# A change to a kernel

A Trainium2 kernel in raw Bass. Each change is traced through the code before it is run; then its result is given, and at the end why.

## The inputs

From the reference program:

~~~python
D_MODEL = 1024
BATCH = 1
SEQ = 256
DEPTH = 2
N_MIXERS = 2
MLA_HEADS = 8
MLA_Q_RANK = 384
MLA_KV_RANK = 256
MLA_NOPE_DIM = 128
MLA_ROPE_DIM = 64
MLA_V_DIM = 128
ROPE_THETA = 10000.0
MOBA_HEADS = 8
MOBA_HEAD_DIM = D_MODEL // MOBA_HEADS
MOBA_BLOCK = 256
MOBA_TOP_K = 3
REL_BUCKETS = 32
REL_MAX_DISTANCE = 1024
D_FF = 4 * D_MODEL
Q_BLOCK = 128
RMS_EPS = 1e-6
N_MLA_LAYERS = (DEPTH + 1) // 2
N_MOBA_LAYERS = DEPTH // 2
N_A_LAYERS = DEPTH // 2
N_B_LAYERS = DEPTH - N_A_LAYERS
HEAD_DIM = 128
GDN_HEADS = D_MODEL // HEAD_DIM
GDN_DK = HEAD_DIM
GDN_DV = HEAD_DIM
GDN_WIDTH = GDN_HEADS * HEAD_DIM
CONV_K = 4
CHUNK = 64
FOX_HEADS = D_MODEL // HEAD_DIM
FOX_WIDTH = FOX_HEADS * HEAD_DIM
EPS = 1e-6
_drawn_inputs = setup_inputs
def setup_inputs(seed=0):
    out = dict(first_inputs(seed))
    for name, value in second_inputs(seed + 1).items():
        if name != "x":
            out[name + "_2"] = value
    return out
def setup_inputs(seed=0):
    import zlib
    import numpy as np
    out = dict(_drawn_inputs(seed))
    spreads = {}
    factors = {'mla_q_a_norm': 3.972,
     'mla_q_nope_norm': 4.613,
     'mla_q_rope_norm': 7.641,
     'mla_k_nope_norm': 5.677,
     'mla_k_rope_norm': 7.695,
     'moba_q_norm': 8.0,
     'moba_k_norm': 8.0,
     'kv_k_norm_2': 6.261,
     'fox_q_norm_2': 8.0,
     'fox_post_norm_2': 2.824}
    for name, (base, spread) in spreads.items():
        noise = np.random.default_rng([zlib.crc32(name.encode()), seed]).standard_normal(out[name].shape)
        drawn = base * np.exp(spread * noise) if base else spread * noise
        out[name] = __import__('jax').numpy.asarray(drawn.astype(out[name].dtype))
    for name, factor in factors.items():
        out[name] = (out[name] * factor).astype(out[name].dtype)
    return out
~~~

## The kernel

This version passes the check below. Parts that the changes do not touch are left out, as marked.

~~~python
import numpy as np
import concourse.bass as bass
import concourse.mybir as mybir
from contextlib import ExitStack
F32 = mybir.dt.float32
F32R = mybir.dt.float32r
BF16 = mybir.dt.bfloat16
I32 = mybir.dt.int32
ALU = mybir.AluOpType
ACT = mybir.ActivationFunctionType
AX = mybir.AxisListType.X
T = 256
# ... lines 13 to 27 left out
CST = {"ident": (0, 128), "mask": (128, 384), "tri": (512, 128), "ones": (640, 128), "tb": (768, 1)}
# ... lines 29 to 33 left out
def bc(ap, dim, n):
    shape = list(ap.shape)
    shape[dim] = n
    return ap.broadcast_to(shape)
# ... lines 38 to 44 left out
    def step(self, ins):
        self.n += 1
        ins.then_inc(self.own, 1)
        return self.n
    def settle(self, n=None):
        self.wait_ge(self.own, self.n if n is None else n)
# ... lines 51 to 99 left out
def bass_two_blocks(nc, A, out):
    ctx = ExitStack()
    with ctx:
# ... lines 103 to 130 left out
        pint = sb("pint", [128, 384])
# ... lines 132 to 135 left out
        P = [ctx.enter_context(nc.psum_tensor(f"ps{i}", [128, 512], F32)) for i in range(8)]
# ... lines 137 to 139 left out
        def K(name):
            a, w = CST[name]
            return cst[:, a:a + w]
# ... lines 143 to 148 left out
        ident = K("ident")
        posT = st[:, 1020:1022].bitcast(I32)
        pqi = pint[:, 0:256].bitcast(I32)
        pki = pint[:, 256:320].bitcast(I32)
        tab = pint[:, 320:352]
        tabs = pint[:, 352:384]
# ... lines 155 to 173 left out
        s_pos, s_cos, s_tb, s_ind, s_bm, s_bs, s_lm = (sem(n) for n in ("s_pos", "s_cos", "s_tb", "s_ind", "s_bm", "s_bs", "s_lm"))
# ... lines 175 to 180 left out
        (s_gx, s_ga, s_gg, s_beta, s_cm, s_cum, s_pre, s_acc, s_cv, s_sl, s_k2, s_st, s_sst, s_lnr, s_rw, s_rwt, s_rT,
         s_rb, s_dt, s_ed, s_kq, s_ba, s_sv, s_vt, s_v, s_zs) = (sem("g_" + n) for n in (
             "gx", "ga", "gg", "beta", "cm", "cum", "pre", "acc", "cv", "sl", "k2", "st", "sst", "lnr", "rw", "rwt", "rT",
             "rb", "dt", "ed", "kq", "ba", "sv", "vt", "v", "zs"))
        s_ip, s_ia, s_id, s_il = ([sem(f"g_{n}{g}") for g in range(4)] for n in ("ip", "ia", "id", "il"))
        s_sp, s_sa, s_sd = ([sem(f"g_{n}{g}") for g in range(4)] for n in ("sp", "sa", "sd"))
        s_gsq, s_gn, s_gt, s_gh, s_gl = (sem("g_" + n) for n in ("gsq", "gn", "gt", "gh", "gl"))
        s_fz, s_fzs, s_fx, s_fe, s_lf, s_fc, s_fcn, s_fct, s_cT, s_fb, s_bb, s_og = (sem("f_" + n) for n in (
            "fz", "fzs", "fx", "fe", "lf", "fc", "fcn", "fct", "cT", "fb", "bb", "og"))
        PAIRS = {C0[s_] - 1 for s_ in ("mlp0", "moba", "mlp1", "gdn")} | {C0["fox"] + 1}
        BANKS = {C0[s_] - 1 for s_ in ("fox", "end")}
# ... lines 192 to 196 left out
                QUARTERS += [(c, 0), (c + 1, 0), (c, 2), (c + 1, 2), (c, 1), (c + 1, 1), (c, 3), (c + 1, 3)]
            elif c not in PAIRS | BANKS:
                QUARTERS += [(c, q) for q in range(4)]
        HALVES = {x: i + 1 for i, x in enumerate(x for x in QUARTERS if x[1] % 2 or x[0] in BANKS)}
        def half(c):
            return HALVES[c, 1]
        def full(c):
            return HALVES[c, 3]
        def done_before(stage):
            return full(C0[stage] - 1)
        LO = []
        for c in range(NC):
            own = [x for x in range(c + 1) if (x in ON_POOL) == (c in ON_POOL)]
            LO.append((s_lop if c in ON_POOL else s_lod, len(own)))
        def wv(buf, c):
            n = CHUNKS[c]["a"] * CHUNKS[c]["b"]
            return buf[c % RING][:, 0:n]
        def wk(buf, c):
            return wv(buf, c).rearrange("p (k n) -> p k n", k=CHUNKS[c]["a"])
        A_PROJ, A_KV, A_Q, A_KT, A_QT, A_QPT, A_KPT, A_SQ, A_AT, A_TR, AB = (
            0, 1408, 5504, 7040, 9088, 11136, 12160, 12416, 13440, 16128, 17528)
        projS = view(A_PROJ, 1408, "p (t n) -> p t n", t=2)
        kvtok = view(A_KV, 4096, "p (t h n) -> p t h n", t=2, h=8)
        qtoks = [view(A_Q + 768 * i, 768, "p (a n) -> p a n", a=4) for i in range(2)]
        m_kT = view(A_KT, 2048, "p (h n) -> p h n", h=8)
        m_qT = view(A_QT, 2048, "p (h n) -> p h n", h=8)
        qpT = view(A_QPT, 1024, "p (h n) -> p h n", h=4)
        kpT = view(A_KPT, 256)
        m_sq = [view(A_SQ + 512 * i, 512) for i in range(2)]
        rt = [view(A_TR + 64 * i, 64, "p (t n) -> p t n", t=2) for i in range(6)]
        rope_t = {(nm, j): view(A_TR + 448 + 64 * (4 * n_ + j), 64, "p (t n) -> p t n", t=2)
                  for n_, nm in enumerate(("ropeq", "ropek")) for j in range(4)}
        q_tmp = view(A_TR + 960, 256)
        pr = [[view(A_TR + o_, 128) for o_ in t_] for t_ in ((0, 128), (256, 1272))]
        biasM = view(AB, 3072, "p (h n) -> p h n", h=8)
        IND_MLA, IND_MLP = A_AT + 640, 8192
# ... lines 233 to 239 stand in the diff
                self.Q = [view(a0 + 768 + 384 * i, 384) for i in range(3)]
                self.PT = [view(a0 + 1920 + 384 * i, 384) for i in range(2)]
                self.base = base
        att = {"mla": Att(A_AT, 0), "moba": Att(11024, 8), "fox": Att(11296, 16)}
        V = view(0, 2048, "p (t n) -> p t n", t=2)
        kT = view(2048, 2048, "p (h n) -> p h n", h=8)
        qT = view(4096, 2048, "p (h n) -> p h n", h=8)
        hbuf = {"q": view(6144, 1024, "p (t n) -> p t n", t=2), "k": view(7168, 1024, "p (t n) -> p t n", t=2)}
        sqs = {"moba": [view(8192 + 512 * i, 512) for i in range(2)], "fox": [view(10240 + 512 * i, 512) for i in range(2)]}
        rq = {"moba": view(9216, 16, "p (t h) -> p t h", t=2), "fox": view(11264, 16, "p (t h) -> p t h", t=2)}
        f_zT = view(8192, 2048, "p (h n) -> p h n", h=8)
        bb = [view(13984 + 384 * i, 384) for i in range(4)]
        gz = [view(15520 + 256 * i, 256) for i in range(2)]
        cT_ = view(16032, 256)
        f_rbc = view(16288, 256)
        xh2 = oth[:, :].rearrange("p (k n) -> p k n", k=8)
        xl2 = otl[:, :].rearrange("p (k n) -> p k n", k=8)
        kS = view(0, 2048, "p (h n) -> p h n", h=8)
        qS = view(2048, 2048, "p (h n) -> p h n", h=8)
        BA = view(4096, 6144, "p (h n) -> p h n", h=8)
        Vt = view(10240, 2048, "p (t h n) -> p t h n", t=2, h=8)
        g_z = view(12288, 2048, "p (t n) -> p t n", t=2)
        pre = [view(14336 + 512 * i, 512) for i in range(2)]
        vS = [view(15360 + 1024 * i, 1024, "p (h n) -> p h n", h=4) for i in range(2)]
        acc2 = [view(15360 + 512 * i, 512, "p (m n) -> p m n", m=2) for i in range(4)]
        Dt = [view(17408 + 768 * i, 768) for i in range(2)]
        sqp = [view(18944 + 256 * i, 256) for i in range(4)]
        rT = view(19968, 256)
        g_rbc = view(20224, 256)
        Ya = view(0, 4096, "p (g n) -> p g n", g=8)
        Ub = [view(18944 + 256 * i, 256) for i in range(4)]
        CONV = ["k0", "q0", "k1", "q1", "v0", "v1"]
        SM = {}
        posf, r0, ss0, ssm, ssn, rm, gk = tile_(2), tile_(2), tile_(2), tile_(6), tile_(6), tile_(6), tile_(1)
        RT = {"mla_x": rsq_tiles(2, 5) + [r0], "mla_c": rsq_tiles(6, 5) + [rm]}
        for n_ in ("k0", "k1", "q0", "q1", "q2", "q3"):
# ... lines 276 to 334 left out
        for s_ in ("moba", "fox"):
            for n_ in HEADS[s_]:
                for j in range(2):
                    HT[s_, n_, j] = len(HT) + 1
        HS = {("mla", n_): i + 1 for i, n_ in enumerate(MLA_POST)}
        for s_ in ("moba", "fox"):
            for n_ in HEADS[s_]:
                HS[s_, n_] = len(HS) + 1
# ... lines 343 to 348 left out
        BIAS_IN_MLA = 3
        AFTER = {"mla": "mlp0", "mlp0": "moba", "moba": "mlp1", "mlp1": "gdn", "gdn": "fox", "fox": "end"}
        C_ORDER = (3, 4, 0, 1, 2)
        XSET = {(s_, 0): (xh, xl, g_) for s_, g_ in (("mla", "attn0"), ("mlp0", "mlp0"), ("moba", "attn1"), ("mlp1", "mlp1"),
# ... lines 353 to 365 left out
        def ind_view(q_):
            a = (IND_MLA if q_ < BIAS_IN_MLA else IND_MLP) + 512 * (q_ % 2)
            return view(a, 512).bitcast(BF16).rearrange("p (g q) -> p g q", g=4 if q_ < 8 else 8)
        bank = {}
        def tensor_program(eng):
# ... lines 371 to 378 left out
            def ring(key, sem_, v):
                b = turn[0]
                turn[0] = 4 + (b - 3) % 4
                take(b, sem_, v)
                bank[key] = b
                return b
            def mm(o, l, r, start):
                return eng.matmul(o, l, r, start=start, stop=True, skip_group_check=True)
            def mm3(o, lh, ll, rh, rl, start):
                mm(o, lh, rh, start)
                mm(o, lh, rl, False)
                return mm(o, ll, rh, False)
# ... lines 391 to 396 left out
            def quarter(c, q):
# ... lines 398 to 435 left out
                elif kind == "back":
# ... lines 437 to 443 left out
                    if t == 0:
# ... lines 445 to 450 left out
                        else:
                            L.wait_ge(s_ol, att[stage].base + d["k0"] + 2)
# ... lines 453 to 485 left out
                elif kind == "pw":
# ... lines 487 to 499 left out
                    for k in range(4):
                        kk = 4 * d["hk"] + k
                        x_ready(stage, kk // 2)
                        if mlp_:
                            mm(P[b][:, :], wh[:, k, s], xpair[:, kk, :], kk == 0)
                            tok = mm(P[b][:, 0:256], wl[:, k, s], xh[:, kk, :], False)
                            continue
                        mm(o, wh[:, k, s], h_[:, kk, :], kk == 0 and m % 2 == 0)
                        mm(o, wh[:, k, s], l_[:, kk, :], False)
                        tok = mm(o, wl[:, k, s], h_[:, kk, :], False)
                    if q % 2 == 0:
                        tok = None
                elif kind == "few":
                    n = d["b"]
                    if q == 0:
                        ring(("few", d["i"]), s_fwd, d["i"] + 1)
                    o = P[bank["few", d["i"]]][0:n, 0:256]
                    for k in (2 * q, 2 * q + 1):
# ... lines 518 to 521 left out
                        mm(o, wh[:, k, :], xh[:, k, :], k == 0)
                        mm(o, wh[:, k, :], xl[:, k, :], False)
                        tok = mm(o, wl[:, k, :], xh[:, k, :], False)
# ... lines 525 to 530 left out
            def to(n, q=0):
                while at[0] < len(QUARTERS) and QUARTERS[at[0]] != (n, q):
                    quarter(*QUARTERS[at[0]])
                    at[0] += 1
            def turn_x(stage, j2):
# ... lines 536 to 544 left out
                else:
                    b = ring(("x", stage, j2), s_xlo, 4 * k + j2 + 1)
# ... lines 547 to 551 left out
            def turn_xf(t, j2):
                L.wait_ge(s_res, 2 * RES["gdn"] + 2 * t + j2 // 2 + 1)
                if t == 0:
                    b = ring(("x", "fox", j2), s_xlo, 4 * XROUND["fox"] + j2 + 1)
# ... lines 556 to 562 left out
            def heads_T(stage, n_, j, src, sem_, v):
                L.wait_ge(sem_, v)
                b = ring(("ht", stage, n_, j), s_hc, HT[stage, n_, j])
# ... lines 566 to 569 left out
            def score(stage, j):
                a = att[stage]
                L.wait_ge(s_hc, max(HT[stage, f"q{j // 4}", j // 2 % 2], HT[stage, f"k{j // 4}", j // 2 % 2]))
                b = ring(("sc", stage, j), s_sx, a.base + j + 1)
                for t, (c0, n) in enumerate(((0, 128), (128, 256))):
                    s = slice(128 * t, 128 * t + 128)
                    ins = mm(P[b][:, c0:c0 + n], qT[:, j, s], kT[:, j, 0:n], True)
                ins.then_inc(s_sc, 1)
            def score_pair(i):
# ... lines 579 to 583 left out
                for j in (2 * i, 2 * i + 1):
                    b = ring(("sc", "mla", j), s_sx, a.base + j + 1)
                    for t, (c0, n) in enumerate(tiles):
                        mm(P[b][:, c0:c0 + n], m_qT[:, j, 128 * t:128 * t + 128], m_kT[:, j, 0:n], t == 0)
                for t, (c0, n) in enumerate(tiles):
                    for j in (2 * i, 2 * i + 1):
                        r_ = slice(64 * (j % 2), 64 * (j % 2) + 64)
                        ins = mm(P[bank["sc", "mla", j]][:, c0:c0 + n], qpT[r_, i, 128 * t:128 * t + 128], kpT[r_, 0:n], False)
                        if t == 1:
                            ins.then_inc(s_sc, 1)
            def turn_p(stage, j):
                a = att[stage]
                L.wait_ge(s_dv, a.base + j + 1)
                b = ring(("tn", stage, j), s_pt, a.base + j + 1)
                for n in range(3):
                    ins = tr(P[b][:, 128 * n:128 * n + 128], a.Q[j % 3][:, 128 * n:128 * n + 128])
                ins.then_inc(s_tn, 1)
            def value(stage, j):
                a = att[stage]
                L.wait_ge(s_pt, a.base + j + 1)
                if stage != "mla":
                    L.wait_ge(s_tm, TM[stage, V_OF[stage][j // 4]] + 2)
                b = ring(("vl", stage, j), s_og if stage == "fox" else s_ol, j + 1 if stage == "fox" else a.base + j + 1)
                v = (lambda t: kvtok[:, t, j, 128:256]) if stage == "mla" else (lambda t: V[:, t, 128 * j:128 * j + 128])
                mm(P[b][:, 0:256], v(0), a.PT[j % 2][:, 0:256], True)
                mm(P[b][:, 128:256], v(1), a.PT[j % 2][:, 256:384], False).then_inc(s_vl, 1)
            def across(i):
                stage = ("gdn", "fox")[i]
                r = RT[stage + "_x"][5]
                L.wait_ge(s_rs, RSQ[stage + "_x"] + 1)
                b = ring(("acr", i), s_acd, i + 1)
                for t in range(2):
                    ins = tr(P[b][:, 128 * t:128 * t + 128], bc(r[:, t:t + 1], 1, 128))
                ins.then_inc(s_act_, 1)
            def few_T(i):
                n, buf = ((16, rT), (8, cT_))[i]
                L.wait_ge(s_fwd, i + 1)
                b = ring(("fwt", i), s_fx if i else s_few, 1)
                for t in range(2):
                    ins = eng.transpose(P[b][:, n * t:n * t + n], buf[0:n, 128 * t:128 * t + 128], ident[0:n, 0:n])
                ins.then_inc(s_fwt, 1)
# ... lines 625 to 637 stand in the diff
                L.wait_ge(s_prj_a, 2)
                L.wait_ge(s_prj_d, 2)
                if i:
                    b = bank["c", j] = i - 1
                    take(b, s_pl, i + 1)
                else:
                    b = ring(("c", j), s_pl, i + 1)
                for t in range(2):
                    ins = tr(P[b][:, 128 * t:128 * t + 128], projS[:, t, 128 * j:128 * j + 128])
                ins.then_inc(s_pt_, 1)
            def kpe_T():
                L.wait_ge(s_kpe, 1)
                b = ring("kpe", s_kp, 1)
                for t in range(2):
                    ins = tr(P[b][:, 128 * t:128 * t + 128], kp[:, t, :])
                ins.then_inc(s_kpT, 1)
            def k_T(g, j):
                heads_T("mla", f"k{g}", j, lambda t, i: kvtok[:, t, 4 * g + 2 * j + i, 0:128], s_hn, HN["mla", f"k{g}"])
            def q_T(i):
                heads_T("mla", f"q{i}", 0, lambda t, i_: qtoks[i % 2][:, 2 * t + i_, 0:128], s_hn, HN["mla", f"q{i}"])
            def qp_T(i):
                L.wait_ge(s_qp, i + 1)
                b = ring(("qp", i), s_qpx, i + 1)
                for t in range(2):
                    ins = tr(P[b][:, 128 * t:128 * t + 128], pr[i % 2][t])
                ins.then_inc(s_qpT, 1)
            def qk_T(stage, n_, j):
                src = hbuf[n_[0]]
                if n_[0] == "k":
                    L.wait_ge(s_hn, HN[stage, n_])
                heads_T(stage, n_, j, lambda t, i: src[:, t, 128 * (2 * j + i):128 * (2 * j + i) + 128], s_tm,
                        TM[stage, PX_OF[stage, n_]] + 2)
            def cum_mm():
                L.wait_ge(s_gg, 1)
                b = ring("cum", s_cum, 1)
                for t in range(2):
                    mm(P[b][:, 8 * t:8 * t + 8], K("tri"), gg[:, t, :], True)
                mm(P[b][:, 16:24], K("ones"), gg[:, 0, :], True).then_inc(s_cm, 1)
            def sums(h):
                L.wait_ge(s_k2, h + 1)
                b = ring(("st", h), s_sst, h + 1)
                for qi in range(2):
                    for t in range(2):
                        a = 2 * t + qi
                        ins = mm(P[b][:, a:a + 1], sqp[(2 * h + qi) % 4][:, 128 * t:128 * t + 128], K("ones")[:, 0:1], True)
                ins.then_inc(s_st, 1)
            def rw_T():
                L.wait_ge(s_rw, 1)
                b = ring("rw", s_rT, 1)
# ... lines 687 to 689 left out
            def row_bc(h):
                L.wait_ge(s_idr, 1)
                L.wait_ge(s_rT, 1)
                b = ring(("rb", h), s_ed, h + 1)
                for j in range(2):
                    o = P[b][:, :].rearrange("p (t a n) -> p t a n", t=2, a=2)[:, :, j, :]
                    ins = mm(o, bc(pick[:, h + 8 * j:h + 8 * j + 1], 1, 128), spread[:, :].rearrange("p (t n) -> p t n", t=2), True)
                ins.then_inc(s_rb, 1)
            def kq(h):
                b1 = ring(("kq1", h), s_ba, h + 1)
                b2 = ring(("kq2", h), s_ba, h + 1)
                for j, src in enumerate((kS, qS)):
                    o = P[b1][:, :].rearrange("p (t a n) -> p t a n", t=2, a=2)[:, :, j, :]
                    mm(o, kS[:, h, 0:128], src[:, h, :].rearrange("p (t n) -> p t n", t=2), True)
                    ins = mm(P[b2][:, 128 * j:128 * j + 128], kS[:, h, 128:256], src[:, h, 128:256], True)
                ins.then_inc(s_kq, 1)
            def v_T(g, hp):
                L.wait_ge(s_sv, g + 1)
                b = ring(("vt", g, hp), s_v, 2 * g + hp + 1)
# ... lines 709 to 717 left out
            def inv_c(p):
                L.wait_ge(s_id[2 * p], 1)
                L.wait_ge(s_id[2 * p + 1], 1)
                b = ring(("ic", p), s_id[2 * p], 2)
                for g in (2 * p, 2 * p + 1):
                    Bb = inv_ops(g)[3]
                    for i, s in enumerate(blk4):
                        a = 32 * (g % 2) + 8 * i
                        ins = mm(P[b][:, a:a + 8], Bb[:, s], own8, True)
                    ins.then_inc(s_ip[g], 1)
            def inv_r(p):
                L.wait_ge(s_id[2 * p], 2)
                b = ring(("ir", p), s_id[2 * p + 1], 2)
                mm(P[b][:, :], blk8, inv_ops(2 * p)[2], True).then_inc(s_ip[2 * p], 1)
            def inv_0(g):
                Yf = inv_ops(g)[1].bitcast(F32)
                L.wait_ge(s_id[g], 3)
                b = ring(("i0", g), s_ia[g], 1)
# ... lines 736 to 738 left out
            def inv_w(g, l):
# ... lines 740 to 745 left out
                b = ring(("iw", g, l), s_ia[g], 2 * l - 4)
                for s in blk4:
                    ins = mm(P[b][:, s], Bb[:, s], Xb[:, s], True)
                ins.then_inc(s_ip[g], 1)
            def inv_x(g, l):
                Xb, Yb, Wb, Bb = inv_ops(g)
                L.wait_ge(s_ia[g], 2 * l - 4)
                b = ring(("ix", g, l), s_id[g], l + 1)
                for s in blk4:
                    ins = mm(P[b][:, s], Yb[:, s], Wb[:, s], True)
                ins.then_inc(s_ip[g], 1)
            def inv_v(g, l):
                Xf = inv_ops(g)[0].bitcast(F32)
                L.wait_ge(s_id[g], l + 1)
                b = ring(("iy", g, l), s_ia[g], 2 * l - 3)
# ... lines 761 to 763 left out
            def inv_f(g):
# ... lines 765 to 767 left out
                b = ring(("if", g), s_id[g], 9)
                for i, s in enumerate(blk4):
                    ins = mm(P[b][:, s], BA[:, 2 * g + i // 2, 512 * (i % 2):512 * (i % 2) + 128], Xf[:, s], True)
                ins.then_inc(s_ip[g], 1)
            def inv_t(g):
                Xf = inv_ops(g)[0].bitcast(F32)
                L.wait_ge(s_id[g], 7)
                b = ring(("it", g), s_ia[g], 9)
# ... lines 776 to 778 left out
            def inv_y(g):
# ... lines 780 to 782 left out
                b = ring(("iyy", g), s_id[g], 10)
                for s in blk4:
                    ins = mm(P[b][:, s], Wb[:, s], Yb[:, s], True)
                ins.then_inc(s_ip[g], 1)
            def sol(h, part):
# ... lines 788 to 791 left out
                if part == 0:
                    L.wait_ge(s_id[g], 10)
                    L.wait_ge(s_v, h // 2 + 1)
                    b = ring(("s0", h), s_sa[p], 3 * r_ + 1)
                    ins = mm(P[b][:, 0:128], Y0, Vt[:, 0, h, :], True)
                elif part == 1:
                    L.wait_ge(s_sa[p], 3 * r_ + 1)
                    b = ring(("s1", h), s_sd[p], r_ + 1)
                    ins = mm(P[b][:, 0:128], BA[:, h, 256:384], U[:, 0:128], True)
                elif part == 2:
                    L.wait_ge(s_sd[p], r_ + 1)
                    b = ring(("s2", h), s_sa[p], 3 * r_ + 2)
                    ins = mm(P[b][:, 0:128], Y1, U[:, 128:256], True)
                else:
                    L.wait_ge(s_sa[p], 3 * r_ + 2)
                    b = ring(("s3", h), s_sa[p], 3 * r_ + 3)
                    mm(P[b][:, 0:128], BA[:, h, 128:256], U[:, 0:128], True)
                    mm(P[b][:, 128:256], BA[:, h, 384:512], U[:, 0:128], True)
                    ins = mm(P[b][:, 128:256], BA[:, h, 640:768], U[:, 128:256], False)
                ins.then_inc(s_sp[p], 1)
            def out_T(i):
                L.wait_ge(s_gn, i + 1)
                b = ring(("go", i), s_gl, i + 1)
# ... lines 815 to 818 left out
            def c_mm():
                L.wait_ge(s_lf, 1)
                b = ring("fc", s_fcn, 1)
                mm(P[b][:, 0:8], K("tri"), lf[:, 0, :], True)
                mm(P[b][:, 8:16], K("ones"), lf[:, 0, :], True)
                mm(P[b][:, 8:16], K("tri"), lf[:, 1, :], False).then_inc(s_fc, 1)
            def c_T():
                L.wait_ge(s_fcn, 1)
                b = ring("fcT", s_cT, 1)
# ... lines 828 to 830 left out
            def c_bc(h):
                L.wait_ge(s_cT, 1)
                b = ring(("cb", h), s_bb, h + 1)
                mm(P[b][:, 0:256], bc(pick[:, 16 + h:17 + h], 1, 128), spread[:, :], True).then_inc(s_fb, 1)
# ... lines 835 to 861 left out
            to(9, 2)
            turn_p("mla", 0)
            score_pair(1)
            turn_p("mla", 1)
            value("mla", 0)
            value("mla", 1)
            to(10, 2)
            k_T(1, 0)
            k_T(1, 1)
            to(10, 3)
            q_T(2)
            qp_T(2)
            to(11, 0)
            turn_p("mla", 2)
            q_T(3)
            score_pair(2)
            turn_p("mla", 3)
            qp_T(3)
            value("mla", 2)
            value("mla", 3)
            score_pair(3)
            to(11, 1)
            turn_p("mla", 4)
            turn_p("mla", 5)
            to(12, 0)
            turn_p("mla", 6)
            value("mla", 4)
            value("mla", 5)
            turn_p("mla", 7)
            value("mla", 6)
            value("mla", 7)
            to(14, 0)
            turn_x("mlp0", 0)
            turn_x("mlp0", 1)
            turn_x("mlp0", 2)
            turn_x("mlp0", 3)
            to(18, 0)
# ... lines 899 to 913 stand in the diff
            turn_x("moba", 1)
            to(46, 2)
            turn_x("moba", 2)
            turn_x("moba", 3)
            to(48, 1)
            qk_T("moba", "q0", 0)
            qk_T("moba", "q0", 1)
            to(51, 1)
            qk_T("moba", "k0", 0)
            qk_T("moba", "k0", 1)
            to(51, 2)
            score("moba", 0)
            score("moba", 1)
            score("moba", 2)
            score("moba", 3)
            to(52, 1)
            turn_p("moba", 0)
            turn_p("moba", 1)
            to(52, 3)
            turn_p("moba", 2)
            to(53, 1)
            turn_p("moba", 3)
            to(56, 0)
            value("moba", 0)
            value("moba", 1)
            to(56, 2)
            qk_T("moba", "q1", 0)
            qk_T("moba", "q1", 1)
            to(57, 0)
            qk_T("moba", "k1", 0)
            qk_T("moba", "k1", 1)
            value("moba", 2)
            score("moba", 4)
            score("moba", 5)
            value("moba", 3)
            to(57, 3)
            turn_p("moba", 4)
# ... lines 951 to 1211 left out
        def scalar_program(eng):
# ... lines 1213 to 1270 left out
            def exp(stage, j):
                a = att[stage]
                J = a.base + j
# ... lines 1274 to 1278 left out
                act(Q[:, 0:128], S[:, 0:128], ACT.Exp, bias=ng[:, 0:1], accum_out=su[:, 0:1])
                act(Q[:, 128:384], S[:, 128:384], ACT.Exp, bias=ng[:, 1:2], accum_out=su[:, 1:2]).then_inc(s_ex, 1)
            def divide(stage, j):
# ... lines 1282 to 1284 left out
                L.wait_ge(s_rcp, a.base + j + 1)
                act(Q[:, 0:128], Q[:, 0:128], ACT.Copy, scale=rc[:, 0:1])
                act(Q[:, 128:384], Q[:, 128:384], ACT.Copy, scale=rc[:, 1:2]).then_inc(s_dv, 1)
            def p_copy(stage, j):
                a = att[stage]
                J = a.base + j
# ... lines 1291 to 1294 left out
            def o_hi(stage, j):
                L.wait_ge(s_vl, att[stage].base + j + 1)
# ... lines 1297 to 1311 left out
            def head_squares(stage, n_):
                i = PX_OF[stage, n_]
                L.wait_ge(s_tm, TM[stage, i] + 2)
                L.wait_ge(s_bm, 12)
# ... lines 1316 to 1427 left out
            def rates():
# ... lines 1429 to 1433 left out
                act(e2, e1, ACT.Ln, bias=1.0).then_inc(s_ga, 1)
# ... lines 1435 to 1449 left out
            def decay(h):
                d = Dt[h % 2]
                L.wait_ge(s_dt, h + 1)
                act(d[:, 256:512], P[bank["rb", h]][:, 256:512], ACT.Exp, bias=cb[:, 16 + h:17 + h])
# ... lines 1454 to 1502 left out
            def forget_ln():
                L.settle()
                act(fe2, fe1, ACT.Ln, bias=1.0).then_inc(s_fe, 1)
# ... lines 1506 to 2079 left out
        def vector_program(eng):
            L = Lane(eng, o_dve)
            def tt(o, a, b, f):
                return eng.tensor_tensor(o, a, b, f)
# ... lines 2084 to 2089 left out
            def lo(c):
                L.wait_ge(s_hi, c + 1)
                tt(wv(wlo, c), wv(raw, c), wv(whi, c), ALU.subtract).then_inc(s_lod, 1)
# ... lines 2093 to 2119 left out
            def logits(stage, j):
                a = att[stage]
                J = a.base + j
# ... lines 2123 to 2128 left out
                if stage == "mla":
                    stt(S, b[:, 0:384], float(1.0 / np.sqrt(192.0)), K("mask"), ALU.mult, ALU.add).then_inc(s_sx, 1)
                else:
                    bias = biasM[:, j, :] if stage == "moba" else bb[j % 4]
                    L.wait_ge(s_rq, (0 if stage == "moba" else 2) + j // 4 + 1)
                    stt(S[:, 0:128], b[:, 0:128], rq[stage][:, 0, j:j + 1], bias[:, 0:128], ALU.mult, ALU.add)
                    stt(S[:, 128:384], b[:, 128:384], rq[stage][:, 1, j:j + 1], bias[:, 128:384], ALU.mult, ALU.add).then_inc(s_sx, 1)
# ... lines 2136 to 2138 left out
            def over_sum(stage, j):
                a = att[stage]
                mx, ng, su, rc = SM[stage, j]
                L.wait_ge(s_ex, a.base + j + 1)
                eng.reciprocal(rc, su).then_inc(s_rcp, 1)
            def o_lo(stage, j):
                L.wait_ge(s_oh, att[stage].base + j + 1)
# ... lines 2146 to 2175 left out
                C3 = float(2 * np.pi - C1 - C2)
                L.settle()
                L.step(ts(rt[1], rt[0], float(1 / (2 * np.pi)), MAGIC, ALU.mult, ALU.add))
                L.settle()
                L.step(ts(rt[1], rt[1], MAGIC, None, ALU.subtract))
                L.settle()
                for c_, src in ((C1, rt[0]), (C2, rt[2]), (C3, rt[2])):
                    L.step(stt(rt[2], rt[1], -c_, src, ALU.mult, ALU.add))
                    L.settle()
                ts(rt[2], rt[2], 3.1415925, -3.1415925, ALU.min, ALU.max).then_inc(s_rop, 1)
            def bias_table():
                L.wait_ge(s_pos, 1)
                ts(pq, pq, K("tb"), None, ALU.subtract).then_inc(s_pos, 1)
                dd, de = pint[:, 64:96], pint[:, 96:128]
                L.step(tt(dd, tab, tabs, ALU.subtract))
                L.settle()
                L.step(copy(tbl[:, 0, :], dd))
                L.settle()
                L.step(tt(de, dd, tbl[:, 0, :], ALU.subtract))
                L.settle()
                L.step(copy(tbl[:, 1, :], de))
                L.settle()
                L.step(tt(dd, de, tbl[:, 1, :], ALU.subtract))
                L.settle()
                copy(tbl[:, 2, :], dd).then_inc(s_tb, 1)
            def bias_ind(q_):
                if q_ == BIAS_IN_MLA:
                    L.wait_ge(s_w, done_before("mlp0"))
                L.wait_ge(s_pos, 2)
                if q_ >= 2:
                    L.wait_ge(s_bm, q_ - 1)
                if q_ < 8:
                    tt(ind_view(q_), bc(pq.unsqueeze(1), 1, 4), bc(pkf[:, 4 * q_:4 * q_ + 4].unsqueeze(2), 2, 256),
                       ALU.is_ge).then_inc(s_ind, 1)
                else:
                    u = 32 + 8 * (q_ - 8)
                    tt(ind_view(q_), bc(pq[:, 128:256].unsqueeze(1), 1, 8), bc(pkf[:, u:u + 8].unsqueeze(2), 2, 128),
# ... lines 2213 to 2225 stand in the diff
                rsq_a(stage + "_x", SQX[stage][1], 1.0 / D)
            def rope_cos():
                L.wait_ge(s_sin, 1)
                L.step(tt(rt[5], rt[5], rt[5], ALU.mult))
                L.settle()
                ts(rt[4], rt[5], -2.0, 1.0, ALU.mult, ALU.add).then_inc(s_cos, 1)
            def rope_table():
                L.wait_ge(s_cos, 1)
                for nm in ("ropeq", "ropek"):
                    for j, (src, hf) in enumerate(((rt[4], 0), (rt[3], 1), (rt[4], 1), (rt[3], 0))):
                        ins = tt(rope_t[nm, j], src, bc(RW(nm)[:, 32 * hf:32 * hf + 32].unsqueeze(1), 1, 2), ALU.mult)
                ins.then_inc(s_cos, 1)
            def proj_scale():
                rsq_done("mla_x")
                L.wait_ge(s_w, full(3))
                for ch, (a, n) in enumerate(((0, 352), (352, 352))):
                    ts(projS[:, 1, a:a + n], P[2 + ch][:, 0:n], r0[:, 1:2], None, ALU.mult).then_inc(s_prj_d, 1)
            def c_lo(i):
                j = C_ORDER[i]
                L.wait_ge(s_ph, i + 1)
                g = C("qa", j) if j < 3 else C("kva", j - 3)
                stt(xl[:, j, :], P[bank["c", j]][:, 0:256], g, xh[:, j, :], ALU.mult, ALU.subtract).then_inc(s_pl, 1)
            def c_mean():
                L.wait_ge(s_csq, 1)
                for i, n in enumerate((384, 256, 64)):
                    ins = ts(ssn[:, 2 * i:2 * i + 2], ssm[:, 2 * i:2 * i + 2], 1.0 / n, None, ALU.mult)
                L.step(ins)
                L.settle()
                rsq_a("mla_c", ssn, 1.0)
            def gain(stage):
                if stage == "mla":
                    tt(gk, C("mlaqn"), C("mlakn"), ALU.mult).then_inc(s_gain, 1)
                elif stage == "moba":
                    tt(SM["gain", "moba"], C("mobaq"), C("mobak"), ALU.mult).then_inc(s_gain, 1)
                else:
                    tt(SM["gain", "fox"], C("foxq"), C("foxk"), ALU.mult).then_inc(s_gain, 1)
# ... lines 2262 to 2280 left out
            def constants_in():
                eng.memset(spread[:, :].bitcast(F32), 0.0)
                eng.memset(pint[:, 320:384], 0.0).then_inc(s_z0, 1)
# ... lines 2284 to 2294 left out
            def k_norm(g):
# ... lines 2296 to 2298 left out
                for t in range(2):
                    ks = kvtok[:, t, 4 * g:4 * g + 4, 0:128]
                    ins = tt(ks, ks, bc(w[:, 4 * t:4 * t + 4].unsqueeze(2), 2, 128), ALU.mult)
# ... lines 2302 to 2311 left out
            def q_norm(i):
# ... lines 2313 to 2315 left out
                tt(qn, qn, bc(RT[n_][5][:, 0:4].unsqueeze(2), 2, 128), ALU.mult).then_inc(s_hn, 1)
# ... lines 2317 to 2327 left out
            def hidden_sum(i, g, hf):
                v = g % 2
                e = 16 * i + 2 * g + hf + 1
                rel = view(2048 * v + 512 * hf, 512)
                sqr = view(2048 * v + 1024 + 512 * hf, 512)
                L.wait_ge(s_rel, e)
                if g >= 2:
                    L.wait_ge(s_hid, e - 4)
                for j in range(2):
                    s = rel[:, 256 * j:256 * j + 256]
                    ins = tt(s, P[4 + 2 * hf + j][:, 0:256], s, ALU.add)
                ins.then_inc(s_sqr, 1)
                L.wait_ge(s_sqr, 2 * e - 1)
                stt(sqr, rel, 0.0, rel, ALU.max, ALU.mult).then_inc(s_sqr, 1)
            def hidden(i, g, hf):
                v = g % 2
                o = 1024 * v + 512 * hf
                sqr = view(2048 * v + 1024 + 512 * hf, 512)
                L.wait_ge(s_hh, 16 * i + 2 * g + hf + 1)
                if g >= 2:
                    L.wait_ge(s_w, full(C0[f"mlp{i}"] + 4 * (g - 2) + 5))
                tt(otl[:, o:o + 512], sqr, oth[:, o:o + 512], ALU.subtract).then_inc(s_hid, 1)
# ... lines 2350 to 2358 left out
            def head_norm(stage, n_):
# ... lines 2360 to 2366 left out
                for t in range(2):
                    kv_ = hbuf["k"][:, t, :].rearrange("p (h n) -> p h n", h=4)
                    ins = tt(kv_, kv_, bc(w[:, 4 * t:4 * t + 4].unsqueeze(2), 2, 128), ALU.mult)
# ... lines 2370 to 2385 left out
            def conv_pre(i):
# ... lines 2387 to 2391 left out
                rb = bc(g_rbc.unsqueeze(1), 1, 2)
# ... lines 2393 to 2432 left out
            def v_beta(g, hp):
# ... lines 2434 to 2437 left out
                for t in range(2):
                    ins = tt(Vt[:, t, h0:h0 + 2, :], src[:, :, t, :], bc(beta[:, t, h0:h0 + 2].unsqueeze(2), 2, 128), ALU.mult)
# ... lines 2440 to 2445 left out
            idb = bc(ident.unsqueeze(1), 1, 4)
            def inv_0(g):
# ... lines 2448 to 2452 left out
                m = bc(bc(blk8.bitcast(F32).unsqueeze(1), 1, 2).unsqueeze(2), 2, 2)
                src = BA[:, 2 * g:2 * g + 2, :].rearrange("p h (z n) -> p h z n", z=6)[:, :, 0:5:4, :]
                tt(Bb.rearrange("p (h z n) -> p h z n", h=2, z=2), src, m, ALU.mult).then_inc(s_id[g], 1)
            def inv_d(p):
# ... lines 2457 to 2460 left out
                own = bc(own8.bitcast(F32).unsqueeze(1), 1, 8)
                tt(d, bc(c.unsqueeze(2), 2, 8), bc(own.unsqueeze(3), 3, 8), ALU.mult).then_inc(s_id[2 * p], 1)
            def inv_b(p):
                y, u = (sub8[:, 64 * i:64 * i + 64].rearrange("p (m i) -> p m i", m=8) for i in range(2))
                own = bc(own8.bitcast(F32).unsqueeze(1), 1, 8)
# ... lines 2466 to 2468 left out
                for s in range(1, 7):
                    L.settle()
                    L.step(tt(u[:, :, s + 1:8], r_[:, :, s + 1:8, s], bc(y[:, :, s:s + 1], 2, 7 - s), ALU.mult))
# ... lines 2472 to 2476 left out
            def inv_e(g):
# ... lines 2478 to 2480 left out
                m = bc(blk8.bitcast(F32).rearrange("p (b i) -> p b i", b=16).unsqueeze(1), 1, 4)
                tt(Yb.rearrange("p (m b i) -> p m b i", m=4, b=16), bc(y.unsqueeze(2), 2, 16), m, ALU.mult).then_inc(s_id[g], 1)
# ... lines 2483 to 2527 left out
            def rates_in():
# ... lines 2529 to 2534 left out
                tt(xx[:, :, 0:8], ab_[:, :, 0:8], bc(RW("dt").unsqueeze(1), 1, 2), ALU.add)
                ts(xx[:, :, 8:16], ab_[:, :, 8:16], -1.0, None, ALU.mult).then_inc(s_gx, 1)
            def rates_out():
# ... lines 2538 to 2540 left out
                stt(gg, sp_[:, :, 0:8], -1.0, bc(ea.unsqueeze(1), 1, 2), ALU.mult, ALU.mult).then_inc(s_gg, 1)
# ... lines 2542 to 2583 left out
            def z_scale(g, hf):
# ... lines 2585 to 2588 left out
                tt(d, P[2 * g + hf][:, :].rearrange("p (m n) -> p m n", m=2), bc(f_rbc.unsqueeze(1), 1, 2),
# ... lines 2590 to 2614 left out
            def decay_bias(h):
                d, m, b = bb[h % 4], K("mask"), P[bank["cb", h]]
# ... lines 2617 to 2641 left out
            bias_ind(0)
# ... lines 2643 to 2646 left out
            bias_ind(1)
# ... lines 2648 to 2655 left out
            bias_add(0)
# ... lines 2657 to 2661 left out
            bias_ind(2)
# ... lines 2663 to 2674 left out
            bias_add(1)
            q_norm(1)
            bias_add(2)
# ... lines 2678 to 2695 left out
            q_norm(2)
            over_sum("mla", 3)
            rsq_b("mla_q3")
            q_norm(3)
            lo(11)
            logits("mla", 4)
            logits("mla", 5)
            o_lo("mla", 2)
            o_lo("mla", 3)
            over_sum("mla", 4)
            over_sum("mla", 5)
            logits("mla", 6)
            logits("mla", 7)
            lo(12)
            over_sum("mla", 6)
            over_sum("mla", 7)
            lo(13)
            o_lo("mla", 4)
            o_lo("mla", 5)
            o_lo("mla", 6)
            o_lo("mla", 7)
            lo(14)
            residual("mla", 0)
            residual("mla", 1)
            xlo("mlp0", 0)
            xlo("mlp0", 1)
            xlo("mlp0", 2)
            xlo("mlp0", 3)
            lo(15)
            lo(16)
            bias_ind(3)
            hidden_sum(0, 0, 0)
            hidden_sum(0, 0, 1)
            lo(17)
            lo(18)
            bias_ind(4)
            hidden(0, 0, 0)
            hidden(0, 0, 1)
            hidden_sum(0, 1, 0)
            bias_ind(5)
            hidden_sum(0, 1, 1)
            lo(19)
            lo(20)
            hidden(0, 1, 0)
            hidden(0, 1, 1)
            bias_add(3)
            lo(21)
            lo(22)
            lo(23)
# ... lines 2745 to 2767 stand in the diff
            hidden(0, 3, 1)
            hidden_sum(0, 4, 0)
# ... lines 2770 to 2790 stand in the diff
            lo(38)
            lo(39)
            hidden(0, 5, 1)
            lo(40)
            lo(41)
            hidden_sum(0, 6, 0)
            hidden_sum(0, 6, 1)
            lo(42)
            lo(43)
            hidden(0, 6, 0)
            hidden_sum(0, 7, 0)
            hidden_sum(0, 7, 1)
            hidden(0, 6, 1)
            hidden(0, 7, 0)
            hidden(0, 7, 1)
            lo(44)
            lo(45)
            lo(46)
            residual("mlp0", 0)
            xlo("moba", 0)
            xlo("moba", 1)
            residual("mlp0", 1)
            lo(47)
            xlo("moba", 2)
            xlo("moba", 3)
            mean_x("moba")
            lo(48)
            rsq_b("moba_x")
            lo(49)
            lo(50)
            lo(51)
            head_sums("moba", "q0")
            head_sums("moba", "k0")
            rsq_b("moba_q0")
            rsq_b("moba_k0")
            head_norm("moba", "k0")
# ... lines 2827 to 2876 left out
            hidden_sum(1, 0, 0)
            hidden_sum(1, 0, 1)
            lo(65)
            lo(66)
            hidden(1, 0, 0)
            hidden(1, 0, 1)
            hidden_sum(1, 1, 0)
# ... lines 2884 to 2886 left out
            hidden_sum(1, 1, 1)
            lo(70)
            lo(71)
            hidden(1, 1, 0)
            variance(1)
            hidden_sum(1, 2, 0)
            hidden_sum(1, 2, 1)
            hidden(1, 1, 1)
            hidden(1, 2, 0)
# ... lines 2896 to 2898 left out
            hidden(1, 2, 1)
            lo(75)
            lo(76)
            hidden_sum(1, 3, 0)
            hidden_sum(1, 3, 1)
            hidden(1, 3, 0)
# ... lines 2905 to 2907 left out
            hidden_sum(1, 4, 0)
            hidden(1, 3, 1)
            hidden_sum(1, 4, 1)
            hidden(1, 4, 0)
            hidden(1, 4, 1)
# ... lines 2913 to 2916 left out
            hidden_sum(1, 5, 0)
            hidden_sum(1, 5, 1)
            lo(84)
            hidden(1, 5, 0)
            lo(85)
            lo(86)
            hidden(1, 5, 1)
            hidden_sum(1, 6, 0)
# ... lines 2925 to 2927 left out
            hidden_sum(1, 6, 1)
            lo(90)
            lo(91)
            hidden(1, 6, 0)
            hidden_sum(1, 7, 0)
            hidden_sum(1, 7, 1)
            hidden(1, 6, 1)
            hidden(1, 7, 0)
            hidden(1, 7, 1)
# ... lines 2937 to 3206 left out
        def gpsimd_program(eng):
            L = Lane(eng, o_pool)
            def tt(o, a, b, f):
                return eng.tensor_tensor(o, a, b, f)
            def lo(c):
                L.wait_ge(s_hi, c + 1)
                n = CHUNKS[c]["a"] * CHUNKS[c]["b"] // 4
                for i in range(4):
                    o = slice(n * i, n * i + n)
                    ins = tt(wv(wlo, c)[:, o], wv(raw, c)[:, o], wv(whi, c)[:, o], ALU.subtract)
                ins.then_inc(s_lop, 1)
            def q_rope(i):
# ... lines 3219 to 3222 left out
                L.step(tt(qp, qp, bc(RT[n_][5][:, 4:8].unsqueeze(2), 2, 64), ALU.mult))
# ... lines 3224 to 3227 left out
                for t in range(2):
                    x1, x2 = q4[:, t, :, 128:160], q4[:, t, :, 160:192]
                    f = [bc(rope_t["ropeq", j][:, t, :].unsqueeze(1), 1, 2) for j in range(4)]
# ... lines 3231 to 3247 left out
            def level(g, l):
                Xb, Yb, Wb, Bb = inv_ops(g)
                L.wait_ge(s_ip[g], 1 if l == 3 else 3 * (l - 1) - 5 - g % 2)
                m = bc(bc(level_mask[:, l - 3, :].unsqueeze(1), 1, 2).unsqueeze(2), 2, 2)
# ... lines 3252 to 3280 left out
        def sync_program(eng):
# ... lines 3282 to 3295 left out
            def small_in():
                small(cst[:, 128:NCST], A["c_cst"][:, 128:NCST])
                small(posT, A["c_posT"])
                small(rows[:, :], bc(A["c_rows"].rearrange("(a d) -> a d", a=1), 0, 128))
                small(pqi, bc(A["positions"], 0, 128))
                for kk in range(4):
                    for u in range(2):
                        a = 128 * u + 32 * kk
                        small(pki[32 * kk:32 * kk + 32, 32 * u:32 * u + 32], bc(A["positions"][:, a:a + 32], 0, 32))
# ... lines 3305 to 3313 left out
            def post_row(stage):
# ... lines 3315 to 3318 left out
                eng.dma_start(GROW[stage], bc(A[stage + "_post_norm_2"].rearrange("(a d) -> a d", a=1), 0, 128)).then_inc(s_pn, 16)
# ... lines 3320 to 3549 left out
~~~

## The check

Each version is built for the chip and then run in the instruction-level simulator with its race detector on. The run must end, and the outputs must be finite and agree with the reference within bounds. A version can fail by a data race, a semaphore race, a deadlock, NaN or inf, wrong values, a read of memory that it has not written, or a refusal by the build. The simulator fills memory that was never written with NaN and refuses most reads of bytes that still belong to an earlier tile.

## Change 1, to the kernel above

~~~diff
--- before.py
+++ after.py
@@ -233,7 +233,8 @@
         kn = view(A_AT + 256, 128, "p (t n) -> p t n", t=2)
         kp = view(A_AT, 256, "p (t n) -> p t n", t=2)
         k_tmp = view(A_AT + 384, 256, "p (a t n) -> p a t n", a=4, t=2)
-        tbl = pint[:, 0:48].bitcast(BF16).rearrange("p (a n) -> p a n", a=3)
+        tbl_row = pint[:, 0:48].bitcast(BF16)
+        tbl = tbl_row.rearrange("p (a n) -> p a n", a=3)
         class Att:
             def __init__(self, a0, base):
                 self.S = [view(a0 + 384 * i, 384) for i in range(2)]
@@ -625,13 +626,21 @@
             def bias_mm(q_):
                 L.wait_ge(s_tb, 1)
                 L.wait_ge(s_ind, q_ + 1)
-                b = ring(("bias", q_), s_bs, q_ + 1)
                 iv = ind_view(q_)
-                for t in range(2 if q_ < 8 else 1):
-                    for g_ in range(4 if q_ < 8 else 8):
-                        for p_ in range(3):
-                            a = 128 * t + 32 * g_
-                            ins = mm(P[b][:, a:a + 32], iv[:, g_, 128 * t:128 * t + 128], tbl[:, p_, :], p_ == 0)
+                if q_ < BIAS_IN_MLA:
+                    b = ring(("bias", q_), s_bs, q_ + 1)
+                    for t in range(2):
+                        for g_ in range(4):
+                            for p_ in range(3):
+                                a = 128 * t + 32 * g_
+                                ins = mm(P[b][:, a:a + 32], iv[:, g_, 128 * t:128 * t + 128], tbl[:, p_, :], p_ == 0)
+                    ins.then_inc(s_bm, 1)
+                    return
+                for z in range(2):
+                    b = ring(("bias", q_, z), s_bs, q_ + 1)
+                    for g_ in range(4):
+                        key = iv[:, g_, 128 * z:128 * z + 128] if q_ < 8 else iv[:, 4 * z + g_, 0:128]
+                        ins = mm(P[b][:, 96 * g_:96 * g_ + 96], key, tbl_row, True)
                 ins.then_inc(s_bm, 1)
             def turn_c(i):
                 j = C_ORDER[i]
@@ -899,15 +908,19 @@
             bias_mm(3)
             to(22, 2)
             bias_mm(4)
+            to(23, 1)
             bias_mm(5)
-            to(26, 0)
+            to(26, 2)
             bias_mm(6)
+            to(27, 1)
             bias_mm(7)
             to(30, 2)
             bias_mm(8)
+            to(31, 1)
             bias_mm(9)
-            to(34, 0)
+            to(34, 2)
             bias_mm(10)
+            to(35, 1)
             bias_mm(11)
             to(45, 2)
             turn_x("moba", 0)
@@ -2213,13 +2226,21 @@
                        ALU.is_ge).then_inc(s_ind, 1)
             def bias_add(q_):
                 L.wait_ge(s_bm, q_ + 1)
-                b = P[bank["bias", q_]]
-                for t in range(2 if q_ < 8 else 1):
-                    base, n, u = (128 * t, 4, 4 * q_) if q_ < 8 else (256, 8, 8 * (q_ - 8))
-                    d = biasM[:, :, base:base + 128].rearrange("p h (k g) -> p h k g", k=4)[:, :, :, u:u + n]
-                    s_ = b[:, 128 * t:128 * t + 32 * n].rearrange("p (g k h) -> p h k g", g=n, k=4)
-                    m_ = K("mask")[:, base:base + 128].rearrange("p (k g) -> p k g", k=4)[:, :, u:u + n]
-                    ins = tt(d, s_, bc(m_.unsqueeze(1), 1, 8), ALU.add)
+                for z in range(2):
+                    base, u = (128 * z, 4 * q_) if q_ < 8 else (256, 8 * (q_ - 8) + 4 * z)
+                    d = biasM[:, :, base:base + 128].rearrange("p h (k g) -> p h k g", k=4)[:, :, :, u:u + 4]
+                    m_ = K("mask")[:, base:base + 128].rearrange("p (k g) -> p k g", k=4)[:, :, u:u + 4]
+                    if q_ < BIAS_IN_MLA:
+                        s_ = P[bank["bias", q_]][:, 128 * z:128 * z + 128].rearrange("p (g k h) -> p h k g", g=4, k=4)
+                        ins = tt(d, s_, bc(m_.unsqueeze(1), 1, 8), ALU.add)
+                        continue
+                    s3 = P[bank["bias", q_, z]][:, 0:384].rearrange("p (g a n) -> p a g n", g=4, a=3)
+                    sp = [s3[:, a, :, :].rearrange("p g (k h) -> p h k g", k=4) for a in range(3)]
+                    L.step(tt(d, sp[0], bc(m_.unsqueeze(1), 1, 8), ALU.add))
+                    L.settle()
+                    L.step(tt(d, sp[1], d, ALU.add))
+                    L.settle()
+                    ins = tt(d, sp[2], d, ALU.add)
                 ins.then_inc(s_bs, 1)
             def mean_x(stage):
                 L.wait_ge(s_ssq, XROUND[stage] + (2 if stage == "fox" else 1))
@@ -2745,23 +2766,23 @@
             hidden_sum(0, 2, 0)
             hidden_sum(0, 2, 1)
             bias_add(4)
+            bias_ind(6)
+            lo(24)
             bias_add(5)
-            bias_ind(6)
             bias_ind(7)
-            lo(24)
             lo(25)
             lo(26)
             hidden(0, 2, 0)
             hidden(0, 2, 1)
             lo(27)
             hidden_sum(0, 3, 0)
+            hidden_sum(0, 3, 1)
+            bias_add(6)
             bias_ind(8)
-            hidden_sum(0, 3, 1)
-            bias_ind(9)
             lo(28)
             level_masks()
-            bias_add(6)
             bias_add(7)
+            bias_ind(9)
             lo(29)
             lo(30)
             hidden(0, 3, 0)
@@ -2770,21 +2791,21 @@
             hidden_sum(0, 4, 1)
             lo(31)
             lo(32)
+            bias_add(8)
+            bias_ind(10)
             lo(33)
             gain("moba")
-            bias_add(8)
+            hidden(0, 4, 0)
             bias_add(9)
-            hidden(0, 4, 0)
             lo(34)
-            bias_ind(10)
             bias_ind(11)
             hidden_sum(0, 5, 0)
-            bias_add(10)
             hidden(0, 4, 1)
             lo(35)
+            hidden_sum(0, 5, 1)
+            bias_add(10)
+            lo(36)
             bias_add(11)
-            lo(36)
-            hidden_sum(0, 5, 1)
             hidden(0, 5, 0)
             variance(0)
             lo(37)
~~~

### Trace

1. The diff, in order.
- `tbl_row`: a flat 96-column BF16 name for `pint[:, 0:48]`; `tbl` becomes its 3 x 32 view.
- `bias_mm`: for q_ < 3 as before, one bank. For q_ >= 3 there are two `ring` calls under the keys `("bias", q_, z)`, each released by `s_bs` at q_ + 1, with four 96-column matmuls per bank. `s_bm` rises once per q_.
- Tensor order: `bias_mm(5)`, (7), (9), (11) move to 23.1, 27.1, 31.1, 35.1; `bias_mm(6)` and (10) move to 26.2 and 34.2. `bias_mm(3)` stays where it was, after `to(18, 0)`.
- `bias_add`: two halves; for q_ >= 3, three adds with `step`/`settle`.
- Vector order: adds, indicators, `hidden_sum` and `lo` are reordered from `hidden_sum(0, 2, 0)` to `bias_add(11)`. The vector lines around `bias_add(3)` are untouched.

2. Matmul operands. `pint[:, 0:48]` is 192 bytes, so 96 BF16. `bias_table` writes the three 32-column parts under `tbl`, and `L.wait_ge(s_tb, 1)` covers the read. Outputs run from 96*g_ to 96*g_ + 96, at most 384 of 512 columns. Every matmul has start True. The Trainium skill (PSUM) says that `first_mm` clears the bits of a whole bank and not its data; nothing accumulates here, so earlier columns keep their values.

3. Are the indices right? At q_ = 3, z = 1: key `iv[:, g_, 128:256]`, base 128, u = 12. At q_ = 11, z = 1: key `iv[:, 4 + g_, 0:128]`, base 256, u = 24 + 4 = 28, so columns 28..31 of 32. The view `(g a n) -> a g n` matches 96*g + 32*a + n. Three parts plus mask give the old sum in another order. These agree.

4. The adds. `tt(d, sp[1], d)` has one PSUM input and one SBUF input, with output and input at identical addresses. Each read of d follows `L.step` and `L.settle`. The third add of z = 0 has no increment, but z = 1 writes other columns, and the vector queue is strict FIFO up to the last `then_inc(s_bs, 1)`. `s_bs` and `s_bm` still end at 12, which suits `L.wait_ge(s_bm, 12)`.

5. Can the second bank of a `bias_mm` block? During mlp0, banks 4..7 carry the up products: `hidden_sum` reads `P[4 + 2 * hf + j]`, so hf 0 frees 4 and 5, and hf 1 frees 6 and 7. `ring` rotates over the same 4..7, and `take(b, sem_, v)` orders a bank against its previous owner. The body of `take` is left out; the bank must nevertheless wait for that reader, or the matmul would overwrite data still to be read.

6. The first trip is q_ = 3, with the tensor queue at chunk 18, quarter 0. The chunk numbers fit up 0 at 14, 15, up 1 at 16, 17, and back 0 from 18 (`hidden` waits `C0 + 4 * (g - 2) + 5`). So group 1 has filled all of banks 4..7 before `bias_mm(3)`. The vector order there is:
`bias_ind(4)`, `hidden(0, 0, 0)`, `hidden(0, 0, 1)`, `hidden_sum(0, 1, 0)`, `bias_ind(5)`, `hidden_sum(0, 1, 1)`, ..., `bias_add(3)`.
`bias_ind(5)` does `L.wait_ge(s_bm, q_ - 1)`, that is `s_bm` >= 4, which only the end of `bias_mm(3)` provides. Banks 6 and 7 are freed by `hidden_sum(0, 1, 1)`, which stands behind that wait. Hence `bias_mm(3)` may use only banks 4 and 5. One bank could satisfy this; two satisfy it only if the rotation starts at 4.

7. Where does the rotation stand? The start value of `turn` and some MLA calls are left out, so two estimates are made.
- Counting MLA ring calls from printed bodies: bias 3, `turn_c` 1 (only i = 0), kpe 1, k_T 4, q_T 4, qp_T 4, scores 8, turn_p 8, values 8, which is 41. Four `turn_x("mla", ...)` make 45. From 4, 45 steps leave the rotation at 5, as 45 mod 4 = 1. Zero or four ring calls for the first x turn give the same.
- From the passing order: let old bias 3 use x. Then 4, 5 use x+1, x+2; 6, 7 use x+3, x; 8, 9 use x+1, x+2; 10, 11 use x+3, x. The old vector order ran `bias_add(10)` and `bias_add(11)` before `hidden_sum(0, 5, 1)`, and `bias_ind(8)` (needing `bias_mm(6)`) before `hidden_sum(0, 3, 1)`. So both x+3 and x must be in {4, 5}. Only x = 5 does this (5 + 3 wraps to 4).
The two agree, provided that no unseen line resets `turn`.

8. With x = 5, new `bias_mm(3)` takes bank 5 for z = 0 and bank 6 for z = 1. Bank 5 is freed by `hidden_sum(0, 1, 0)`. Bank 6 waits for `hidden_sum(0, 1, 1)`, behind `bias_ind(5)`, which waits `s_bm` >= 4, behind `bias_mm(3)`'s last matmul in bank 6. The tensor queue and the vector queue wait on each other. `s_bm` stays at 3.

9. Could `bias_ind(5)` pass early? `s_bm` has one increment per q_, so after q_ = 0..2 it is 3. It cannot.

10. Remaining places. For q_ = 6, `hidden_sum(0, 3, 1)` now precedes `bias_add(6)` and `bias_ind(8)`; for q_ = 10, `hidden_sum(0, 5, 1)` precedes `bias_add(10)`. So later pairs of banks are free in time. `bias_ind(6)` follows `bias_add(4)`, `bias_ind(7)` follows `bias_add(5)`, and 8 to 11 likewise follow the adds that imply their `s_bm`. The corresponding move was not made for group 1. The scalar order and RING are left out.

11. Weighing. Operands, indices and the new adds hold. The fault met first is the cycle at `bias_mm(3)`: two banks are needed where only the hf 0 pair, entered at bank 5, is half available. It does not depend on timing, only on the rotation, which two estimates put at 5. The forecast is a deadlock in the first up groups of mlp0; the remaining doubt is an unseen reset of `turn`.

Verdict before the run: it deadlocks (chance of passing: 12 in 100).

### Result

The version deadlocked.

~~~text
DeadlockException: Deadlock detected!
simulate(): machine quiescent with 39 timeline(s) still parked — deadlock:
  core 0 I-5621: parked on SemWait { wait: SyncWait { sync_type: semaphore, id: 115, ant_name: Some("s_lod"), wait_mode: sem_ge_imm, wait_value: Some(20), wait_reg: None }, receive_overhead_ns: 0 }
  core 0 I-6160: parked on SemWait { wait: SyncWait { sync_type: semaphore, id: 173, ant_name: Some("s_sqr"), wait_mode: sem_ge_imm, wait_value: Some(8), wait_reg: None }, receive_overhead_ns: 8 }
  core 0 I-7708: parked on SemWait { wait: SyncWait { sync_type: semaphore, id: 151, ant_name: Some("s_bm"), wait_mode: sem_ge_imm, wait_value: Some(4), wait_reg: None }, receive_overhead_ns: 7 }
[cut]
~~~

## Trying a fix

Steps 6 and 8 found it. `s_bm` >= 4 is `bias_ind(5)`'s wait; `s_sqr` >= 8 is the second increment of `hidden_sum(0, 1, 1)`, e = 4, queued behind it. `s_lod` >= 20 likely follows through `lo(19)`. The message is cut. A repair must free bank 6 first.

~~~diff
--- before.py
+++ after.py
@@ -2754,6 +2754,6 @@
             hidden(0, 0, 1)
             hidden_sum(0, 1, 0)
+            hidden_sum(0, 1, 1)
             bias_ind(5)
-            hidden_sum(0, 1, 1)
             lo(19)
             lo(20)
~~~

`hidden_sum(0, 1, 1)` needs only group 1's products, so it frees banks 6 and 7 before the vector queue waits for `s_bm` >= 4, and `bias_mm(3)` can finish. At the later pairs both sums already precede the waiting indicator. The nine extra `ring` turns shift the rotation by one for later stages, where a left-out fixed bank use or scalar order could hide a second fault. That risk looks small. Chance of passing: 87 in 100.

The patched version passed the check.

The pass confirms that the move breaks the cycle; the patched version was not run on a chip. Bank 6 stays an estimate through left-out lines. It cures the fault and keeps the change; `bias_ind(5)` now also waits for that sum's input. "needs only group 1's products" omits `L.wait_ge(s_rel, e)`, at 4. "must free bank 6 first" is too strong: one bank for q_ = 3, as before, would also avoid the wait.

## Why change 1 failed

The rule comes from the code: a tensor block that takes a bank waits for that bank's previous reader, so that reader may not stand on the vector queue behind a wait for the same block's completion. Before the change, `bias_mm(3)` took one bank, 5 by the rotation count, whose reader stood ahead of `bias_ind(5)`; that protected the order.

The cycle lies in the program's own semaphore waits, so a chip would hang too (not run).

The trace in hindsight. The forecast was right. Step 8 decided it, and the patched version, which changes only the order that step 8 names, passed.

The recount in step 7 holds: 41 ring calls and 4 give 45, one past a multiple of four, so bank 5 from a start at bank 4. The old order of `bias_add(10)` and `bias_add(11)` before `hidden_sum(0, 5, 1)`, with that of `bias_ind(8)` before `hidden_sum(0, 3, 1)`, independently leaves only x = 5.

Steps 5 and 7 rested partly on the left-out body of `take`, the start of `turn` and unseen MLA calls. The deadlock fits their answer and speaks against a reset of `turn` to 4, which would have given `bias_mm(3)` banks 4 and 5.

To carry over. When a block on one queue begins to take two banks of a rotation instead of one, work out which banks it gets at each call, and check that no reader that frees one of them is queued behind a wait for that same block's completion.
